# A change to a kernel

A Trainium2 kernel in raw Bass. Each change is traced through the code before it is run; then its result is given, and at the end why.

## The inputs

From the reference program:

~~~python
D_MODEL = 1024
BATCH = 1
SEQ = 512
DEPTH = 2
DEC_BATCH = 8
DEC_SEQ = 1
PAST_LEN = 1024
PAGE_SIZE = 128
HEAD_DIM = 64
ROT_DIM = HEAD_DIM // 4
ROPE_THETA = 500000.0
NSA_HEADS = 8
NSA_GROUPS = 2
NSA_HPG = NSA_HEADS // NSA_GROUPS
CMP_STRIDE = 16
CMP_BLOCK = 2 * CMP_STRIDE
SEL_BLOCK = 64
TOP_N = 16
WINDOW = 512
SB_HEADS = 4
FOX_HEADS = 4
FORGET_BIAS_INIT = 3.0
Q_BLOCK = 128
NSA_W = NSA_HEADS * HEAD_DIM
NSA_KV_W = NSA_GROUPS * HEAD_DIM
SB_W = SB_HEADS * HEAD_DIM
FOX_W = FOX_HEADS * HEAD_DIM
N_IN = NSA_W + 6 * NSA_KV_W + 3 * NSA_HEADS + 3 * SB_W + 3 * FOX_W + FOX_HEADS + 3 * D_MODEL
D_FF = ((8 * D_MODEL + 3 * 256 - 1) // (3 * 256)) * 256
SEL_FORCE_SCORE = 1.0e4
NEG_INF = -1.0e30
RMS_EPS = 1e-6
kernel_name = 'nsa_stickbreak_fox_hybrid_step'
~~~

The reference program's inputs, by name, type and shape:

~~~text
x_prompt: float32 [1, 512, 1024]
x_sample: float32 [8, 1, 1024]
cache_nsa_cmp_kv: float32 [2, 80, 128, 2, 2, 64]
cache_nsa_sel_kv: float32 [2, 80, 128, 2, 2, 64]
cache_sb_kv: float32 [2, 80, 128, 2, 4, 64]
cache_fox_kv: float32 [2, 80, 128, 2, 4, 64]
cache_fox_logf: float32 [2, 80, 128, 4]
state_nsa_win_kv: float32 [2, 8, 512, 2, 2, 64]
page_table: int32 [8, 8]
norm_mix_g: float32 [2, 1024]
norm_ffn_g: float32 [2, 1024]
norm_final_g: float32 [1024]
w_in: float32 [2, 1024, 5916]
b_forget: float32 [2, 4]
cmp_pos: float32 [2, 32, 64]
w_cmp_k: float32 [2, 2048, 64]
w_cmp_v: float32 [2, 2048, 64]
w_up_nsa: float32 [2, 512, 1024]
w_up_sb: float32 [2, 256, 1024]
w_up_fox: float32 [2, 256, 1024]
w_out: float32 [2, 1024, 1024]
w_ffn_gate: float32 [2, 1024, 2816]
w_ffn_up: float32 [2, 1024, 2816]
w_ffn_down: float32 [2, 2816, 1024]
~~~

## The kernel

This version passes the check below. Parts that the changes do not touch are left out, as marked.

~~~python
import concourse.bass as bass
from concourse import mybir
from contextlib import ExitStack
import numpy as np
P = 128
D = 1024
KD = D // P
SEQ, NS = 512, 8
T = SEQ + NS
H2 = T // 2
TT = SEQ // P
DEPTH = 2
PAST, PAGE = 1024, 128
NPG = PAST // PAGE
# ... lines 15 to 34 left out
NATV = (SELV, WINV, SBV, SBV + 1, FXV, FXV + 1)
# ... lines 36 to 57 left out
USLOTS = 6
NKU = UNITS.index(("selv", 0, 0))
KSTEPS = {"cmp": 2, "selk": 2, "wink": 1, "fxk": 2, "sbk": 2}
UT = (4, 5, 6, 7, 12, 13, 14, 15)
# ... lines 62 to 68 stand in the diff
STEPS = ([(("selk", b, 0), ("selk", b + 4, 0), j) for b in range(4) for j in range(2)]
         + [(("wink", b, 0), ("wink", b + 4, 0), 0) for b in range(4)]
         + [(("fxk", b, h), ("sbk", b, h), j) for b in range(NS) for h in range(2) for j in range(2)])
# ... lines 72 to 132 left out
def u_dmas(u):
    return {"cmp": 4, "selk": 8, "selv": 8, "wink": 1, "winv": 1}.get(u[0], 4)
# ... lines 135 to 141 stand in the diff
             kc_own=2, ck_ev=1, cvt_ps=1, cvt_ev=1,
             kt_ps=ksteps, kt_ev=ksteps, kt_ea=CMPT, cs_ps=16, cs_ev=8, cvs_ps=2, cvs_ev=2,
# ... lines 144 to 147 left out
             sc_ps=1, sc_nm=1, sc_exp=1, sc_p=1, pg_ps=1, drop=1, snew=3, s_ev=4, s_nm=3, s_exp=3, s_p=3,
             zt_ps=1, z_abs=1, z_sp=1, zc_ps=1, z_w=1, z_sum=1, dg=3,
# ... lines 150 to 156 stand in the diff
    ALU, ACT, AX = mybir.AluOpType, mybir.ActivationFunctionType, mybir.AxisListType
    PER = layer_counts()
    ctx = ExitStack()
    with ctx:
        def sb(name, shape, dt=f32):
            return ctx.enter_context(nc.sbuf_tensor(name, shape, dt))
        xT = sb("xT", [P, KD, T])
        hT = sb("hT", [P, KD, T])
        PT = sb("PT", [P, NT, T])
        ring = sb("ring", [P, RING, 4096])
        ARENA = 6500
        arena = sb("arena", [P, ARENA])
        units = sb("units", [P, USLOTS, 1024])
        vnat = sb("vnat", [P, len(NATV), TT, P])
# ... lines 171 to 191 left out
        posT = sb("posT", [P, DEPTH, STRIDE])
# ... lines 193 to 197 left out
        pc = sb("pc", [64, 64])
        pgb = sb("pgb", [64, 72])
# ... lines 200 to 205 stand in the diff
        ps = ctx.enter_context(nc.psum_tensor("ps", [P, 8, 512], f32))
        def ar(at, *shape):
            n = int(np.prod(shape))
            v = arena[:, at:at + n]
            if len(shape) == 1:
                return v
            names = "abcd"[:len(shape)]
            return v.rearrange(f"p ({' '.join(names)}) -> p {' '.join(names)}", **dict(zip(names, shape)))
        posn = ar(5120, DEPTH, P)[0:STRIDE]
        sq, rs, rinv = ar(0, 2, T), ar(2 * T, T), ar(3 * T, T)
# ... lines 216 to 223 left out
        SS, PTs, SW, PTw = ar(0, 1025), ar(1028, NPG, 64), ar(1544, 513), ar(2060, 4, 64)
        SF, PTf = ar(2320, 1025), ar(3348, NPG, 32)
        za, zsp, zw = ar(3604, 256), ar(3860, 256), ar(4116, NPG, 32)
        acc = ar(0, 256)
        ZS = arena[64:96, 0:1024]
        LFP = ar(4880, 512)[0:NS * NPG]
        KT = [ar(5396, 2, 512), ar(2320, 2, 512)]
        dg = ar(4372, 3, 64)[0:64]
# ... lines 232 to 246 stand in the diff
            return hT[:, 4 * (l // 2):4 * (l // 2) + 4, l % 2 * H2:(l % 2 + 1) * H2]
        def merged(l):
            first = UT[4 * (l // 2)]
            return PT[:, first:first + 4, l % 2 * H2:(l % 2 + 1) * H2]
# ... lines 251 to 256 stand in the diff
        def C(name, rows=P):
            a, n = CONST[name]
# ... lines 259 to 265 left out
        sems = {}
# ... lines 267 to 286 left out
        def at(eng, name, l, n):
            assert n >= 1, name
            return count(eng, l, PER[name], n + CREDIT.get(name, 0) + BASE.get(name, 0))
# ... lines 290 to 329 left out
        def half(ap):
            return ap.rearrange("p (h t) -> p h t", h=2)
        def pair(b):
            return ps[:, b:b + 2, 0:H2]
        block = ctx.enter_context(nc.Block())
        @block.sync
        def _(sp):
            dma = sp.dma_start
            dma(cst[:, :], A["consts"][:, 0:NKEEP]).then_inc(sems["const_in"], 16)
            dma(hT[:, :, :].rearrange("p a b -> p (a b)")[:, 0:NCONST - NKEEP], A["consts"][:, NKEEP:NCONST]).then_inc(sems["const_in"], 16)
            dma(ar(0, TT, D), A["x_prompt"][0].rearrange("(t p) d -> p t d", p=P)).then_inc(sems["const_in"], 16)
            dma(ar(TT * D, D)[0:NS], A["x_sample"].rearrange("b s d -> (b s) d")).then_inc(sems["const_in"], 16)
            with nc.allow_non_contiguous_dma(reason="norm gains and biases: a few kilobytes, once"):
# ... lines 343 to 345 left out
                dma(gam[:, 2 * DEPTH, :], A["norm_final_g"].rearrange("(k p) -> p k", p=P)).then_inc(sems["const_in"], 16)
# ... lines 347 to 398 left out
            def load_unit(l, n):
# ... lines 400 to 402 left out
                slot, sem = units[:, n % USLOTS, :], sems[f"u{n % USLOTS}"]
# ... lines 404 to 418 left out
                def free():
                    sp.wait_ge(sems[src[0]], at(sp, src[0], Layer(0 if m >= 0 else -1), src[1]))
                if kind == "fxk" and h == 1:
                    first = page(b * NPG)
# ... lines 423 to 432 left out
                else:
# ... lines 434 to 439 left out
                    first = page(b * NPG + h * k)
# ... lines 441 to 462 left out
            sp.wait_ge(sems["win_dma"], 16 * DEPTH)
        @block.tensor
        def _(pe):
            mm = nc.tensor.matmul
            def tp(o, i, n):
                return nc.tensor.transpose(o, i, ident[0:n, 0:n])
# ... lines 469 to 471 left out
            for k in range(KD):
                if k >= 2:
                    pe.wait_ge(sems["x_upd"], k - 1)
                for t in range(TT):
                    tp(ps[:, 2 * (k % 2), t * P:(t + 1) * P], ar(0, TT, D)[:, t, k * P:(k + 1) * P], P)
                tp(ps[:, 2 * (k % 2) + 1, 0:NS], ar(TT * D, D)[0:NS, k * P:(k + 1) * P], NS).then_inc(sems["xt_ps"], 1)
# ... lines 478 to 480 left out
            def norm(l, w):
                pe.wait_ge(sems["x_upd"], count(pe, l, PER["x_upd"], w * KD + KD - 2))
                for k in range(KD):
                    pe.wait_ge(sems["sq_ready"], at(pe, "sq_ready", l, w * KD + k + 1))
                    mm(ps[:, 0, 0:H2], C("ones")[:, 0:P], sq[:, k % 2, 0:H2], start=k == 0, stop=k == KD - 1)
                    mm(ps[:, 1, 0:H2], C("ones")[:, 0:P], sq[:, k % 2, H2:T], start=k == 0, stop=k == KD - 1).then_inc(sems["sq_used"], 1)
# ... lines 487 to 493 left out
            def project(l):
                def post(i):
                    pe.wait_ge(sems["proj_ev"], at(pe, "proj_ev", l, i + 1))
                    if i in ROPE:
# ... lines 498 to 503 left out
                        mm(ps[:, 5, 0:H2], rot, PT[:, i, H2:T], start=True, stop=True).then_inc(sems["rot_ps"], 1)
                def nat(i):
# ... lines 506 to 512 left out
                    for t in range(TT):
                        last = tp(ps[:, 6 + n % 2, t * P:(t + 1) * P], PT[:, i, t * P:(t + 1) * P], P)
                    last.then_inc(sems["nat_ps"], 1)
                for i in range(NT):
                    c = i // 4 if i < 8 else 2 if i < 10 else 3 + (i - 10) // 4
                    w = weights_in(pe, l, ("in", c)).rearrange("p (k n) -> p k n", k=KD)
# ... lines 519 to 529 stand in the diff
                        for t in range(TT):
                            for k in range(KD):
                                mm(ps[:, 5, 264 + 28 * t:292 + 28 * t], hT[:, k, t * P:(t + 1) * P], w[:, k, 256:284], start=k == 0, stop=k == KD - 1)
                        for k in range(KD):
                            last = mm(ps[0:NS, 4, 264:292], hT[:, k, SEQ:T], w[:, k, 256:284], start=k == 0, stop=k == KD - 1)
# ... lines 535 to 552 left out
            def compress(l):
# ... lines 554 to 585 left out
                for q in range(4):
# ... lines 587 to 593 left out
                    if q == 0:
                        pe.wait_ge(sems["ck_ev"], at(pe, "ck_ev", l, 1))
                        tp(ps[0:NCP, 1, 0:P], ckP[:, 1, 0:NCP], P).then_inc(sems["cvt_ps"], 1)
# ... lines 597 to 750 left out
            def score_s(l, i):
# ... lines 752 to 756 left out
                lo, hi = slice(0, 32), slice(32, 64)
                if kind == "fxk":
                    bank, first, qa, qb = 6 + h, b == 0 and j == 0, qf[:, j, b, :], qs[:, j, b, :]
                else:
                    bank, first, qa, qb = 6 + j, b == 0, qn[:, b, lo], qn[:, b + 4, hi]
# ... lines 762 to 848 left out
            def seven(l, g, w1, w2, ws, base, x, t, free):
                def product(bank, w, a, first=False):
                    for k in range(KD // 2):
                        last = mm(ps[:, bank, 0:H2], w[:, k, :], a[:, k, :], start=first and k == 0, stop=True, skip_group_check=True)
                    return last
                def ready(name, n):
                    pe.wait_ge(sems[name], at(pe, name, l, n))
                lo, hi = slice(0, P), slice(P, 2 * P)
                for q in range(2):
                    free("a", q)
                    product(3 * q, w1[q][:, :, lo], x(0), True).then_inc(sems["f_1"], 1)
                for q in range(2):
                    free("b", q)
                    product(3 * q + 1, w2[q][:, :, lo], x(2), True).then_inc(sems["f_11"], 1)
                for q in range(2):
                    ready("t_sum", base + 1)
                    ready("w_sum", 4 * (g + q) + 1)
                    free("d", q)
                    product(3 * q + 2, ws[q][0], t[0], True)
                for q in range(2):
                    ready("t_sum", base + 2)
                    ready("w_sum", 4 * (g + q) + 3)
                    ready("c_1", g + q + 1)
                    product(3 * q, ws[q][1], t[1]).then_inc(sems["f_u"], 1)
                for q in range(2):
                    ready("t_sum", base + 3)
                    ready("c_u", g + q + 1)
                    product(3 * q, ws[q][2], t[2]).then_inc(sems["f_22"], 1)
                for q in range(2):
                    ready("t_sum", base + 4)
                    ready("c_3", g + q + 1)
                    product(3 * q, w2[q][:, :, hi], t[3]).then_inc(sems["f_21"], 1)
                for q in range(2):
                    ready("w_sum", 4 * (g + q) + 4)
                    ready("d_22", g + q + 1)
                    product(3 * q + 2, ws[q][3], x(3)).then_inc(sems["f_12"], 1)
            def merge(l):
# ... lines 886 to 893 left out
                for hf in range(2):
# ... lines 895 to 905 left out
                    for br in range(3):
                        w1, w2 = halves(weights_in(pe, l, ("mg", hf, br)), KD)
                        i = 3 * hf + br
                        def free(bank, q):
# ... lines 910 to 920 left out
                for hf in range(2):
                    w1, w2 = halves(weights_in(pe, l, ("out", hf)), KD)
                    def free(bank, q):
                        if hf:
                            pe.wait_ge(sems["x_upd"], at(pe, "x_upd", l, (1 if bank == "a" else 3) + q))
# ... lines 926 to 928 left out
                        elif bank == "b":
                            wait("u_ready", 8)
                            wait("d_11", 2 * NMG - 1 + q)
                        else:
                            wait("d_12", 2 * NMG - 1 + q)
                    seven(l, 2 * (NMG + hf), w1, w2, [[MS[q][0], MS[q][1], w1[q][:, :, P:2 * P], MS[q][2]] for q in range(2)], 4, merged, OT_, free)
            def ffn(l):
                lo, hi = slice(0, P), slice(P, 2 * P)
# ... lines 937 to 958 stand in the diff
                        if m >= 1:
                            pe.wait_ge(sems[name], at(pe, name, l, m))
                    w1, w2 = (weights_in(pe, l, ("down", n, h))[:, 0:NK * 256].rearrange("p (k n) -> p k n", k=NK) if not h else
                              ring[:, CHUNKS.index(("down", n, h)) % RING, 0:NK * 256].rearrange("p (k n) -> p k n", k=NK) for h in range(2))
                    got("r_7", n)
                    if n == 0:
                        pe.wait_ge(sems["hid"], at(pe, "hid", l, 4 * (NK // 2 + 1)))
                    long(a, w1[:, :, lo], hidden(0)).then_inc(sems["p_1"], 1)
                    weights_in(pe, l, ("down", n, 1))
                    got("r_2", n)
# ... lines 969 to 992 stand in the diff
                project(l)
                compress(l)
                attend(l)
                merge(l)
                norm(l, 1)
# ... lines 998 to 1015 stand in the diff
                    if k >= 2:
# ... lines 1017 to 1023 stand in the diff
                         SBK: ("sb", 0), SBK + 1: ("sb", P), SBV: ("sb", 256), SBV + 1: ("sb", 256 + P),
                         FXK: ("fox", 0), FXK + 1: ("fox", P), FXV: ("fox", 256), FXV + 1: ("fox", 256 + P)}
                def store(n):
                    t = NAT[n]
                    act.wait_ge(sems["nat_ev"], at(act, "nat_ev", l, n + 1))
                    src = vnat[:, NATV.index(t), :, :] if t in NATV else rows(knat[:, NATK.index(t), :])
# ... lines 1030 to 1038 left out
                def gates():
                    act.wait_ge(sems["gate_ev"], at(act, "gate_ev", l, 1))
                    fn(gnat[:, :, 0:24], gnat[:, :, 0:24], ACT.Sigmoid)
                    fn(gsmp[:, 0:24], gsmp[:, 0:24], ACT.Sigmoid).then_inc(sems["gate_sig"], 1)
                    fn(lft[:, :, :], lfn[:, :, :], ACT.Abs)
                    fn(lfst[:, :], lfs[:, :], ACT.Abs).then_inc(sems["lf_abs"], 1)
# ... lines 1045 to 1048 left out
                    fn(lfst[:, :], lfst[:, :], ACT.Ln, bias=1.0).then_inc(sems["lf_ln"], 1)
                stored = 0
                for i in range(NT):
                    act.wait_ge(sems["proj_ps"], at(act, "proj_ps", l, i + 1))
                    fn(half(PT[:, i, :]), pair(2 * (i % 2)), ACT.Copy, scale=SCALE if i in QTILES else 1.0).then_inc(sems["proj_ev"], 1)
# ... lines 1054 to 1094 left out
            def link(ins):
                acts[0] += 1
                ins.then_inc(sems["act_chain"], 1)
                act.wait_ge(sems["act_chain"], count(act, layer[0], ACT_CHAIN, acts[0]))
# ... lines 1099 to 1107 left out
            def turn(l, n, hh):
# ... lines 1109 to 1114 left out
                if SOFT[u][1] == "cmp":
                    fn(PTb[0:NCP, 0, 0, i * P:(i + 1) * P], ps[0:NCP, 2, 0:P], ACT.Copy).then_inc(sems["pt_ev_a"], 1)
# ... lines 1117 to 1119 left out
            def values(l, u):
                idx, br = SOFT[u]
                if br in ("win", "fox"):
                    act.wait_ge(sems["pv_done"], at(act, "pv_done", l, 2 * u + 2))
                    fn(PT[:, idx if idx < 4 else FXQ + idx - 4, 0:SEQ], ps[:, 3, :], ACT.Copy).then_inc(sems["o_ev"], 1)
            zp = ps[:, 0:3, :].rearrange("p b c -> p (b c)")[:, 0:1280]
            def stick(l, hd):
# ... lines 1127 to 1133 left out
                fn(zt, zt, ACT.Ln, bias=1.0).then_inc(sems["sb_ln"], 1)
            def behind(l, hd):
# ... lines 1136 to 1138 left out
                fn(wb, zp, ACT.Exp).then_inc(sems["sb_w"], 1)
# ... lines 1140 to 1151 left out
            def zs(l, part):
# ... lines 1153 to 1157 left out
                elif part == 3:
                    act.wait_ge(sems["z_sum"], at(act, "z_sum", l, 1))
                    fn(zw[:, :, :].rearrange("p j c -> p (j c)"), za, ACT.Exp).then_inc(sems["z_w"], 1)
# ... lines 1161 to 1164 left out
            def merge(l):
                for hf in range(2):
                    for m in range(12):
# ... lines 1168 to 1170 left out
                        fn(half(UP[:, m, :]), pair(2 * ((m + 3 * hf) % 4)), ACT.Copy).then_inc(sems["mt_ev"], 1)
                    for br in range(3):
                        i = 3 * hf + br
                        def copies(name, made, f, t):
                            for q in range(2):
# ... lines 1176 to 1178 left out
                                fn(MG[:, q, f, t * H2:(t + 1) * H2], ps[:, 3 * q, 0:H2], ACT.Copy).then_inc(sems[made], 1)
                        def sigmoid(name, f, t):
                            for q in range(2):
                                to = MG[:, q, f, t * H2:(t + 1) * H2]
                                act.wait_ge(sems[name], at(act, name, l, 2 * i + q + 1))
                                fn(to, ps[:, 3 * q, 0:H2] if name == "f_21" else to, ACT.Sigmoid).then_inc(sems["sig"], 1)
# ... lines 1185 to 1191 left out
            def ffn(l):
                def copies(name, j, made, m):
                    for q in range(2):
                        act.wait_ge(sems[name], at(act, name, l, (0 if name in ("d_11", "d_12") else 2 * NOUT) + 2 * (NMG + j) + q + 1))
                        fn(FT[:, (m, (4, 5, None, 6)[m])[q]], ps[:, 3 * q, 0:H2], ACT.Copy).then_inc(sems[made], 1)
                def silu(name, j, m):
                    act.wait_ge(sems[name], at(act, name, l, (0 if name in ("d_11", "d_12") else 2 * NOUT) + 2 * (NMG + j) + 1))
                    fn(FT[:, m], ps[:, 0, 0:H2] if name == "f_21" else FT[:, m], ACT.Silu).then_inc(sems["silu"], 1)
                for j in range(NF // 2):
                    if j:
                        act.wait_ge(sems["hid"], at(act, "hid", l, 4 * j))
# ... lines 1203 to 1221 left out
            act.wait_ge(sems["y_ev"], KD)
            act.dma_start(out["y_prompt"][0].rearrange("(t p) d -> p t d", p=P), PT[:, 0:8, :].rearrange("p a b -> p (a b)")[:, 0:4096]
                          .rearrange("p (t d) -> p t d", t=TT)).then_inc(sems["y_dma"], 16)
            act.dma_start(out["y_sample"].rearrange("b s d -> (b s) d"), PT[0:NS, 8:10, :].rearrange("p a b -> p (a b)")[:, 0:D]).then_inc(sems["y_dma"], 16)
            act.wait_ge(sems["y_dma"], 32)
            act.wait_ge(sems["out_dma"], DEPTH * PER["out_dma"])
        @block.gpsimd
        def _(pool):
            with pool.Fori(0, DEPTH) as i0:
# ... lines 1231 to 1246 left out
                lo, hi = slice(0, P), slice(P, 2 * P)
                for i, ch in enumerate([("mg", hf, br) for hf in range(2) for br in range(3)] + [("out", hf) for hf in range(2)]):
                    w = weights_in(pool, l, ch).rearrange("p (k q n) -> p k q n", k=KD, q=2)
                    for q in range(2):
                        g = 2 * i + q
                        a11, a12, a21, a22 = (w[:, 0:4, q, lo], w[:, 4:8, q, lo], w[:, 0:4, q, hi], w[:, 4:8, q, hi])
                        s1, s2, s4 = MS[q]
# ... lines 1254 to 1258 left out
                        tt(s1, a21, a22, ALU.add).then_inc(sems["w_sum"], 1)
                        pool.wait_ge(sems["w_sum"], at(pool, "w_sum", l, 4 * g + 1))
                        apart(pool)
                        tt(a21, a11, a21, ALU.subtract).then_inc(sems["w_sum"], 1)
                        tt(s2, s1, a11, ALU.subtract).then_inc(sems["w_sum"], 1)
                        pool.wait_ge(sems["w_sum"], at(pool, "w_sum", l, 4 * g + 3))
                        apart(pool)
                        if i:
                            pool.wait_ge(sems["f_12"], at(pool, "f_12", l, g - 1))
                            apart(pool)
                        tt(s4, a12, s2, ALU.subtract).then_inc(sems["w_sum"], 1)
                pool.wait_ge(sems["f_12"], at(pool, "f_12", l, 2 * (NMG + NOUT)))
                apart(pool)
                for j in range(NF // 2):
                    w = weights_in(pool, l, ("ffn", j)).rearrange("p (q k n) -> p q k n", q=2, k=KD)
# ... lines 1274 to 1282 stand in the diff
                        pool.wait_ge(sems["w_sum"], at(pool, "w_sum", l, 8 * (NMG + NOUT) + 4 * g + 1))
                        apart(pool)
                        tt(s2, s1, a11, ALU.subtract).then_inc(sems["w_sum"], 1)
                        pool.wait_ge(sems["w_sum"], at(pool, "w_sum", l, 8 * (NMG + NOUT) + 4 * g + 3))
                        apart(pool)
                        tt(s4, a12, s2, ALU.subtract).then_inc(sems["w_sum"], 1)
                for n in range(4):
                    w1, w2 = (weights_in(pool, l, ("down", n, h))[:, 0:NK * 256].rearrange("p (k n) -> p k n", k=NK) for h in range(2))
                    a11, a12, a21, a22 = w1[:, :, lo], w2[:, :, lo], w1[:, :, hi], w2[:, :, hi]
                    if n == 0:
                        pool.wait_ge(sems["f_12"], at(pool, "f_12", l, NG))
                    else:
                        pool.wait_ge(sems["p_7"], at(pool, "p_7", l, n))
                    apart(pool)
                    tt(DS[0], a21, a22, ALU.add).then_inc(sems["dw_sum"], 1)
                    tt(DS[1], a11, a21, ALU.subtract).then_inc(sems["dw_sum"], 1)
                    pool.wait_ge(sems["dw_sum"], at(pool, "dw_sum", l, 4 * n + 1))
                    apart(pool)
                    tt(DS[2], DS[0], a11, ALU.subtract).then_inc(sems["dw_sum"], 1)
                    pool.wait_ge(sems["dw_sum"], at(pool, "dw_sum", l, 4 * n + 3))
                    apart(pool)
                    tt(DS[3], a12, DS[2], ALU.subtract).then_inc(sems["dw_sum"], 1)
        @block.vector
        def _(dve):
            v = nc.vector
            chain, layer = [0], [0]
            def link(ins):
                chain[0] += 1
                ins.then_inc(sems["dve_chain"], 1)
                dve.wait_ge(sems["dve_chain"], count(dve, layer[0], DVE_CHAIN, chain[0]))
            def own(ins, name, l, n):
                ins.then_inc(sems[name], 1)
                dve.wait_ge(sems[name], at(dve, name, l, n))
# ... lines 1316 to 1318 left out
            last = v.tensor_copy(maskb[:, P:4 * P], hT[:, :, :].rearrange("p a b -> p (a b)")[:, 0:3 * P])
# ... lines 1320 to 1324 left out
            for k in range(KD):
                dve.wait_ge(sems["xt_ps"], k + 1)
                v.tensor_copy(xT[:, k, 0:SEQ], ps[:, 2 * (k % 2), :])
                v.tensor_copy(xT[:, k, SEQ:T], ps[:, 2 * (k % 2) + 1, 0:NS]).then_inc(sems["x_upd"], 1)
# ... lines 1329 to 1339 stand in the diff
                    dve.wait_ge(sems["proj_ev"], at(dve, "proj_ev", l, i + 1))
                    dve.wait_ge(sems["rot_ps"], at(dve, "rot_ps", l, r + 1))
                    v.tensor_tensor(half(ropet), pair(4), half(C("sin")), ALU.mult)
                    link(v.tensor_tensor(PT[:, i, :], PT[:, i, :], C("cos"), ALU.mult))
                    v.tensor_tensor(PT[:, i, :], PT[:, i, :], ropet, ALU.add).then_inc(sems["rope_done"], 1)
                def nat(i):
                    n = NAT.index(i)
                    dve.wait_ge(sems["nat_ps"], at(dve, "nat_ps", l, n + 1))
                    dst = vnat[:, NATV.index(i), :, :].rearrange("p t c -> p (t c)") if i in NATV else knat[:, NATK.index(i), :]
# ... lines 1349 to 1372 left out
                v.scalar_tensor_tensor(lfs[:, :], lfs[:, :], 0.0, lfst[:, :], ALU.min, ALU.subtract).then_inc(sems["lf_done"], 1)
# ... lines 1374 to 1384 left out
                v.tensor_scalar(ncum[:, :], ps[0:4, 4, :], -1.0, None, ALU.mult).then_inc(sems["cum_ev"], 1)
# ... lines 1386 to 1425 left out
            def weigh(l, n):
# ... lines 1427 to 1435 left out
                v.reciprocal(rr[:, b, :], sm[:, b, :]).then_inc(sems["rr_ready"], 1)
# ... lines 1437 to 1455 left out
            def sc(l, part):
                if part == 0:
                    dve.wait_ge(sems["sc_ps"], at(dve, "sc_ps", l, 1))
                    v.tensor_reduce(s1[:, 0:1], ps[0:64, 5, 64:64 + NCS], AX.X, ALU.max, negate=True).then_inc(sems["sc_nm"], 1)
                elif part == 1:
# ... lines 1461 to 1463 left out
                    v.tensor_scalar(pc[:, 0:NCS], pc[:, 0:NCS], s1[:, 2:3], None, ALU.mult).then_inc(sems["sc_p"], 1)
# ... lines 1465 to 1501 left out
            def soft(l, i):
# ... lines 1503 to 1514 left out
                v.tensor_reduce(s1[0:rows, c:c + 1], S[0:rows], AX.X, ALU.max, negate=True).then_inc(sems["s_nm"], 1)
            def weigh_s(l, i):
# ... lines 1517 to 1523 left out
                v.tensor_scalar(dg[0:rows, i, 0:rows], ident[0:rows, 0:rows], S[0:rows, n:n + 1], None, ALU.mult).then_inc(sems["dg"], 1)
# ... lines 1525 to 1534 left out
            def value_s(l, b, h):
# ... lines 1536 to 1539 left out
                for rows, c0, w, new in ((slice(0, 64), P * (b // 4), P, b % 4 == 0), (slice(64, 128), 0, 256, b == 0)):
                    o, mine, to = ps[rows, 4 + 3 * (b % 2), 0:w], C("mine")[rows, b:b + 1], acc[rows, c0:c0 + w]
# ... lines 1542 to 1546 left out
            def attend(l):
# ... lines 1548 to 1552 left out
                for g in range(G):
                    r = slice(g * DH, (g + 1) * DH)
                    for t in range(4):
                        v.tensor_copy(PT[r, t, SEQ:T], ps[r, 6, g * 4 + t:g * 4 + t + 57:8])
                    for f in range(2):
                        v.tensor_copy(PT[r, FXQ + f, SEQ:T], ps[r, 6, 64 + f * 16 + g:64 + f * 16 + g + 15:2])
                        last = v.tensor_copy(PT[r, SBQ + f, SEQ:T], ps[r, 6, 96 + f * 16 + g:96 + f * 16 + g + 15:2])
# ... lines 1560 to 1565 stand in the diff
            def merge(l):
                sums(l, 0, quarter, MT)
                a, b, d = ([ps[:, 3 * q + i, 0:H2] for q in range(2)] for i in range(3))
                for hf in range(2):
                    for br in range(3):
                        i = 3 * hf + br
                        def add(name, copied, bank, f, t, made):
                            for q in range(2):
                                to = MG[:, q, f, t * H2:(t + 1) * H2]
                                dve.wait_ge(sems[name], at(dve, name, l, 2 * i + q + 1))
                                dve.wait_ge(sems[copied], at(dve, copied, l, 2 * i + q + 1))
                                v.tensor_tensor(to, to, bank[q], ALU.add).then_inc(sems[made], 1)
                        def mult(f):
                            for q in range(2):
# ... lines 1580 to 1583 left out
                                if br == 0:
                                    dve.wait_ge(sems["mt_ev"], at(dve, "mt_ev", l, 12 * hf + c + 1))
                                    v.tensor_tensor(u, sg, up, ALU.mult).then_inc(sems["mul"], 1)
# ... lines 1587 to 1600 left out
                for hf in range(2):
                    g = 2 * (NMG + hf)
                    def add(name, t, h, bank, to, n=None):
                        for q in range(2):
# ... lines 1605 to 1610 left out
                            if to:
                                last.then_inc(sems[to], 1)
                    add("f_1", 0, 0, a, "c_1")
                    add("f_11", 0, 0, b, None, "c_1")
                    add("f_u", 0, 1, a, "c_u")
                    add("f_22", 1, 1, a, "c_3")
# ... lines 1617 to 1625 stand in the diff
                    def mult(m, other, name):
                        i = (0, 3, 2, 1).index(m)
                        dve.wait_ge(sems["silu"], at(dve, "silu", l, 4 * j + i + 1))
                        dve.wait_ge(sems[name], at(dve, name, l, {"d_11": 2 * NMG, "d_12": 2 * NMG}.get(name, 2 * (NMG + NOUT)) + 2 * j + 2))
                        v.tensor_tensor(PT[:, 2 * j + m // 2, m % 2 * H2:(m % 2 + 1) * H2], FT[:, m], other, ALU.mult).then_inc(sems["hid"], 1)
                    for q in range(2):
                        dve.wait_ge(sems["f_11"], at(dve, "f_11", l, 2 * (NMG + NOUT + j) + q + 1))
                        dve.wait_ge(sems["c_1"], at(dve, "c_1", l, 2 * (NMG + NOUT + j) + q + 1))
                        v.tensor_tensor(c11[q], c11[q], b[q], ALU.add).then_inc(sems["d_11"], 1)
                    for q in range(2):
                        dve.wait_ge(sems["c_3"], at(dve, "c_3", l, 2 * (NMG + NOUT + j) + q + 1))
                        v.tensor_tensor(c22[q], c22[q], d[q], ALU.add).then_inc(sems["d_22"], 1)
                    mult(0, c11[1], "d_11")
                    mult(3, c22[1], "d_22")
                    mult(2, a[1], "f_21")
                    for q in range(2):
                        dve.wait_ge(sems["f_12"], at(dve, "f_12", l, 2 * (NMG + NOUT + j) + q + 1))
                        v.tensor_tensor(c12[q], c12[q], d[q], ALU.add).then_inc(sems["d_12"], 1)
                    mult(1, c12[1], "d_12")
# ... lines 1645 to 1656 stand in the diff
                    def add(x, bank):
                        return v.tensor_tensor(x, x, bank, ALU.add)
                    dve.wait_ge(sems["p_1"], at(dve, "p_1", l, n + 1))
                    own(add(x11, a), "r_1", l, n + 1)
                    dve.wait_ge(sems["p_2"], at(dve, "p_2", l, n + 1))
                    add(x11, b).then_inc(sems["r_2"], 1)
                    dve.wait_ge(sems["p_6"], at(dve, "p_6", l, n + 1))
                    own(add(x12, a), "r_u", l, n + 1)
                    dve.wait_ge(sems["p_3"], at(dve, "p_3", l, n + 1))
                    own(add(x12, e), "r_3", l, n + 1)
                    add(x12, d).then_inc(sems["x_upd"], 1)
                    dve.wait_ge(sems["p_7"], at(dve, "p_7", l, n + 1))
                    add(x22, a)
                    own(add(x21, a), "r_7", l, n + 1)
                    add(x22, d).then_inc(sems["r_d"], 1)
                    dve.wait_ge(sems["p_4"], at(dve, "p_4", l, n + 1))
                    add(x21, f).then_inc(sems["x_upd"], 1)
            with dve.Fori(0, DEPTH) as i:
                l = layer[0] = in_layers(dve, i)
                v.tensor_copy(gl[:, :, :], gam[:, bass.ds(2 * i, 2), :])
                v.tensor_copy(posL[:, :], posT[:, bass.ds(i, 1), :].rearrange("p a c -> p (a c)"))
                link(v.tensor_copy(bfl[:, :], bfb[:, bass.ds(i, 1), :].rearrange("p a c -> p (a c)")))
                norm(l, 0, lambda k: gl[:, 0, k:k + 1])
                project(l)
# ... lines 1681 to 1687 stand in the diff
            chain[0] = 0
            norm(DEPTH, 0, lambda k: gam[:, 2 * DEPTH, k:k + 1])
            yp = PT[:, 0:8, :].rearrange("p a b -> p (a b)")[:, 0:4096].rearrange("p (t d) -> p t d", t=TT)
# ... lines 1691 to 1698 stand in the diff
        c, n = CONST[name]
        t[0:a.shape[0], c:c + n] = a.reshape(a.shape[0], n)
# ... lines 1701 to 1756 left out
~~~

## The check

Each version is built for the chip and then run in the instruction-level simulator with its race detector on. The run must end, and the outputs must be finite and agree with the reference within bounds. A version can fail by a data race, a semaphore race, a deadlock, NaN or inf, wrong values, a read of memory that it has not written, or a refusal by the build. The simulator fills memory that was never written with NaN and refuses most reads of bytes that still belong to an earlier tile.

## Change 1, to the kernel above

~~~diff
--- before.py
+++ after.py
@@ -62,7 +62,7 @@
 OUT_DONE = (1, 3, 0, 2, 5, 7, 4, 6)
 NMG, NOUT = 6, 2
 NG = 2 * (NMG + NOUT) + NF
-ACT_CHAIN, DVE_CHAIN = 12, 86
+ACT_CHAIN, DVE_CHAIN = 12, 88
 PAIRS = [("nsa", t) for t in range(4)] + [("fox", 0), ("fox", 1)]
 SOFT = [(p, br) for p in range(4) for br in ("cmp", "sel", "win")] + [(4, "fox"), (5, "fox")]
 ITEMS = [(u, i) for u in range(len(SOFT)) for i in range(TT)]
@@ -135,7 +135,7 @@
 def layer_counts():
     items = len(ITEMS)
     ksteps = CMPT + len(TURNS)
-    c = dict(sq_ready=2 * KD, sq_used=2 * KD, rs_ready=2, h_ready=2 * KD, x_upd=2 * KD,
+    c = dict(sq_ready=2 * KD, sq_used=2 * KD, rs_ready=4, h_ready=4 * KD, x_upd=2 * KD,
              proj_ps=NT, proj_ev=NT, rot_ps=len(ROPE), rope_done=len(ROPE), nat_ps=len(NAT), nat_ev=len(NAT),
              new_ps=1, new_ev=1, gate_ps=1, gate_ev=1, gate_sig=1, lf_abs=1, lf_ln=1, lf_done=1, cum_ps=1, cum_ev=1,
              sig_dma=32, lf_in=16 * NS * NPG, out_dma=16 * (len(NAT) + len(STORED) + 2), q_ev=1, new_ready=1,
@@ -150,7 +150,7 @@
              v_sel=2 * NS, v_fox=2 * NS, v_sb=2 * NS, acc_up=NS, so_ps=1, so_ev=1,
              mt_ps=24, mt_ev=24, sig=48, mul=24, u_ready=8, t_sum=12, w_sum=4 * NG,
              f_1=NG, f_11=NG, f_u=NG, f_22=NG, f_21=NG, f_12=NG, c_1=NG, c_u=NG, c_3=NG, d_11=NG - 4, d_22=NG, d_12=NG - 4, silu=2 * NF, hid=2 * NF,
-             t_down=9, dw_sum=16, p_1=4, p_2=4, p_6=4, p_3=4, p_7=4, p_4=4, r_1=4, r_2=4, r_u=4, r_3=4, r_7=4, r_d=4)
+             t1_down=6, t23_down=12, t4_down=1, dw_sum=16, p_1=4, p_2=4, p_6=4, p_3=4, p_7=4, p_4=4, r_1=4, r_2=4, r_u=4, r_3=4, r_7=4, r_d=4)
     return c
 def build(nc, A, out):
     f32, bf16, i32 = mybir.dt.float32, mybir.dt.bfloat16, mybir.dt.int32
@@ -200,6 +200,7 @@
         s1 = sb("s1", [64, 32])
         pgt = sb("pgt", [1, NS * NPG], i32)
         epsb = sb("epsb", [P, 1])
+        root = sb("root", [P, 1])
         gl = sb("gl", [P, 2, KD])
         posL = sb("posL", [P, STRIDE])
         bfl = sb("bfl", [P, 4])
@@ -232,15 +233,17 @@
         DM, pcT, t17 = ar(4564, 160)[0:NS], ar(4724, 64)[0:64], ar(4788, 4, 20)[0:64]
         UP = ar(0, 12, T)
         FT = ar(0, 7, H2)
-        BT = ar(2080, 4, KD // 2, H2)
         WS = [units[:, :, :].rearrange("p a b -> p (a b)")[:, 2048 * i:2048 * (i + 1)].rearrange("p (s k n) -> p s k n", s=4, k=KD // 2)
-              for i in range(3)]
+              for i in range(2)]
         allunits, allvnat = (units[:, :, :].rearrange("p a b -> p (a b)"), vnat[:, :, :, :].rearrange("p a b c -> p (a b c)"))
         MG = allvnat[:, 0:8 * H2].rearrange("p (q f t) -> p q f t", q=2, f=2)
         NK = NF // 2
-        DT = [v.rearrange("p (k t) -> p k t", k=NK) for v in
-              (vnat[:, :, :, :].rearrange("p a b c -> p (a b c)")[:, 0:NK * H2], hT[:, :, :].rearrange("p a b -> p (a b)")[:, 0:NK * H2], ar(2080, NK * H2))]
-        DS = [units[:, :, :].rearrange("p a b -> p (a b)")[:, 1408 * i:1408 * (i + 1)].rearrange("p (k n) -> p k n", k=NK) for i in range(4)]
+        def by_k(v):
+            return v.rearrange("p (k t) -> p k t", t=H2)
+        U0, V0, H0 = units[:, :, :].rearrange("p a b -> p (a b)"), vnat[:, :, :, :].rearrange("p a b c -> p (a b c)"), hT[:, :, :].rearrange("p a b -> p (a b)")
+        D1, D4 = by_k(V0[:, 0:NK * H2]), by_k(ar(2080, NK * H2))
+        D2 = [by_k(U0[:, 4096:4096 + 7 * H2])[:, k] for k in range(7)] + [by_k(ar(5200, 4 * H2))[:, k] for k in range(4)]
+        DS = [space[:, 1408 * i:1408 * (i + 1)].rearrange("p (k n) -> p k n", k=NK) for space in (U0, H0) for i in range(2)]
         def hidden(l):
             return PT[:, NK * (l // 2):NK * (l // 2) + NK, l % 2 * H2:(l % 2 + 1) * H2]
         def quarter(l):
@@ -251,6 +254,7 @@
         def three(space, in_place):
             t = [space[:, 4 * H2 * i:4 * H2 * (i + 1)].rearrange("p (k t) -> p k t", k=4) for i in range(3)]
             return [t[0], t[1], in_place, t[2]]
+        BT = three(arena[:, 2080:2080 + 12 * H2], quarter(1))
         MT, OT_ = three(allunits, quarter(1)), three(hT[:, :, :].rearrange("p a b -> p (a b)"), merged(1))
         MS = [[(allunits[:, 3120 + 512 * i:3632 + 512 * i] if i < 5 else allvnat[:, 8 * H2:8 * H2 + 512]).rearrange("p (k n) -> p k n", k=4)
                for i in range(3 * q, 3 * q + 3)] for q in range(2)]
@@ -519,11 +523,13 @@
                     j = i - (0, 4, 8, 10, 14, 18)[c]
                     if i >= 2:
                         pe.wait_ge(sems["proj_ev"], at(pe, "proj_ev", l, i - 1))
-                    for k in range(KD):
-                        if i == 0:
-                            pe.wait_ge(sems["h_ready"], at(pe, "h_ready", l, k + 1))
+                    for k in range(KD if i else 0):
                         mm(ps[:, 2 * (i % 2), 0:H2], w[:, k, j * P:(j + 1) * P], hT[:, k, 0:H2], start=k == 0, stop=k == KD - 1)
                         last = mm(ps[:, 2 * (i % 2) + 1, 0:H2], w[:, k, j * P:(j + 1) * P], hT[:, k, H2:T], start=k == 0, stop=k == KD - 1)
+                    for t in range(2 if i == 0 else 0):
+                        for k in range(KD):
+                            pe.wait_ge(sems["h_ready"], at(pe, "h_ready", l, t * KD + k + 1))
+                            last = mm(ps[:, t, 0:H2], w[:, k, 0:P], hT[:, k, t * H2:(t + 1) * H2], start=k == 0, stop=k == KD - 1)
                     last.then_inc(sems["proj_ps"], 1)
                     if i == WINV:
                         pe.wait_ge(sems["rope_done"], at(pe, "rope_done", l, ROPE.index(WINK)))
@@ -937,22 +943,24 @@
                 for j in range(NF // 2):
                     w = weights_in(pe, l, ("ffn", j)).rearrange("p (q k n) -> p q k n", q=2, k=KD)
                     w1, w2 = [w[:, q, 0:KD // 2] for q in range(2)], [w[:, q, KD // 2:KD] for q in range(2)]
-                    ws = [[WS[(2 * j + q) % 3][:, i] for i in (0, 2, 1, 3)] for q in range(2)]
+                    ws = [[WS[(2 * j + q) % 2][:, i] for i in (0, 2, 1, 3)] for q in range(2)]
                     def free(bank, q):
                         if j == 0:
+                            if bank == "b":
+                                pe.wait_ge(sems["rs_ready"], at(pe, "rs_ready", l, 4))
                             if bank != "d":
-                                pe.wait_ge(sems["h_ready"], at(pe, "h_ready", l, KD + (KD // 2 if bank == "a" else KD)))
+                                pe.wait_ge(sems["h_ready"], at(pe, "h_ready", l, 2 * KD + (KD // 2 if bank == "a" else KD)))
                         elif bank == "a":
                             name, n = (("silu", 4 * (j - 1) + 3), ("hid", 4 * (j - 1) + 3))[q]
                             pe.wait_ge(sems[name], at(pe, name, l, n))
                         else:
                             name = {"b": "d_11", "d": "d_12"}[bank]
                             pe.wait_ge(sems[name], at(pe, name, l, 2 * (NMG + j - 1) + q + 1))
-                    seven(l, 2 * (NMG + NOUT + j), w1, w2, ws, 8, quarter, [BT[:, i] for i in range(4)], free)
+                    seven(l, 2 * (NMG + NOUT + j), w1, w2, ws, 8, quarter, BT, free)
                 a, b, d, e, f = 6, 7, 2, 3, 4
                 def long(bank, w, x, first=True):
                     for k in range(NK):
-                        last = mm(ps[:, bank, 0:H2], w[:, k, :], x[:, k, :], start=first and k == 0, stop=True, skip_group_check=True)
+                        last = mm(ps[:, bank, 0:H2], w[:, k, :], x[k] if x is D2 else x[:, k, :], start=first and k == 0, stop=True, skip_group_check=True)
                     return last
                 for n in range(4):
                     def got(name, m):
@@ -969,24 +977,24 @@
                     if n == 0:
                         pe.wait_ge(sems["hid"], at(pe, "hid", l, 2 * NF))
                     long(b, w2[:, :, lo], hidden(2)).then_inc(sems["p_2"], 1)
-                    got("t_down", 6)
+                    got("t1_down", 6)
                     got("dw_sum", 4 * n + 1)
                     got("r_d", n)
-                    long(d, DS[0], DT[0])
-                    got("t_down", 7)
+                    long(d, DS[0], D1)
+                    got("t23_down", 11)
                     got("dw_sum", 4 * n + 3)
                     got("r_1", n + 1)
-                    long(a, DS[2], DT[1], False).then_inc(sems["p_6"], 1)
+                    long(a, DS[2], D2, False).then_inc(sems["p_6"], 1)
                     got("dw_sum", 4 * n + 4)
                     got("r_3", n)
                     long(e, DS[3], hidden(3)).then_inc(sems["p_3"], 1)
-                    got("t_down", 8)
+                    got("t23_down", 12)
                     got("r_u", n + 1)
                     long(a, DS[1], hidden(1), False).then_inc(sems["p_7"], 1)
-                    got("t_down", 9)
+                    got("t4_down", 1)
                     if n:
                         pe.wait_ge(sems["x_upd"], at(pe, "x_upd", l, KD + 2 * n))
-                    long(f, w2[:, :, hi], DT[2]).then_inc(sems["p_4"], 1)
+                    long(f, w2[:, :, hi], D4).then_inc(sems["p_4"], 1)
             with pe.Fori(0, DEPTH) as i:
                 l = in_layers(pe, i)
                 norm(l, 0)
@@ -998,18 +1006,19 @@
                 ffn(l)
             norm(DEPTH, 0)
             for k in range(KD):
-                pe.wait_ge(sems["h_ready"], at(pe, "h_ready", DEPTH, k + 1))
+                pe.wait_ge(sems["h_ready"], at(pe, "h_ready", DEPTH, KD + k + 1))
                 if k >= 2:
                     pe.wait_ge(sems["y_ev"], k - 1)
                 for t in range(TT):
-                    tp(ps[:, 4 + 2 * (k % 2), t * P:(t + 1) * P], hT[:, k, t * P:(t + 1) * P], P)
-                tp(ps[0:NS, 5 + 2 * (k % 2), 0:P], hT[:, k, SEQ:T], P).then_inc(sems["y_ps"], 1)
+                    tp(ps[:, 2 + 2 * (k % 2), t * P:(t + 1) * P], hT[:, k, t * P:(t + 1) * P], P)
+                tp(ps[0:NS, 3 + 2 * (k % 2), 0:P], hT[:, k, SEQ:T], P).then_inc(sems["y_ps"], 1)
         @block.scalar
         def _(act):
             fn = nc.scalar.activation
             act.wait_ge(sems["const_ok"], 1)
             act.wait_ge(sems["init_z"], 2)
             def norm(l, w):
+                fn(root[:, :], epsb[:, :], ACT.Sqrt)
                 for k in range(KD):
                     act.wait_ge(sems["x_upd"], at(act, "x_upd", l, k + 1)) if w else act.wait_ge(sems["x_upd"], count(act, l, PER["x_upd"], k + 1))
                     tile = OUT_DONE[k] if w else k
@@ -1017,7 +1026,8 @@
                         act.wait_ge(sems["sq_used"], at(act, "sq_used", l, w * KD + k - 1))
                     fn(sq[:, k % 2, :], xT[:, tile, :], ACT.Square).then_inc(sems["sq_ready"], 1)
                 act.wait_ge(sems["sq_used"], at(act, "sq_used", l, (w + 1) * KD))
-                fn(half(rs), pair(0), ACT.Sqrt, bias=epsb[:, 0:1], scale=1.0 / D).then_inc(sems["rs_ready"], 1)
+                for t in range(2):
+                    fn(rs[:, t * H2:(t + 1) * H2], ps[:, t, 0:H2], ACT.Sqrt, bias=epsb[:, 0:1], scale=1.0 / D).then_inc(sems["rs_ready"], 1)
             def project(l):
                 rows = lambda a: a.rearrange("p (t c) -> p t c", t=TT)
                 names = {CMPK: ("cmp", 0), CMPV: ("cmp", P), SELK: ("sel", 0), SELV: ("sel", P), WINK: ("win", 0), WINV: ("win", P),
@@ -1274,9 +1284,9 @@
                     for q in range(2):
                         g = 2 * j + q
                         a11, a12, a21, a22 = (w[:, q, 0:4, lo], w[:, q, 4:8, lo], w[:, q, 0:4, hi], w[:, q, 4:8, hi])
-                        s1, s3, s2, s4 = (WS[g % 3][:, i] for i in range(4))
-                        if g >= 3:
-                            pool.wait_ge(sems["f_12"], at(pool, "f_12", l, 2 * (NMG + NOUT) + g - 2))
+                        s1, s3, s2, s4 = (WS[g % 2][:, i] for i in range(4))
+                        if g >= 2:
+                            pool.wait_ge(sems["f_12"], at(pool, "f_12", l, 2 * (NMG + NOUT) + g - 1))
                         apart(pool)
                         tt(s1, a21, a22, ALU.add).then_inc(sems["w_sum"], 1)
                         tt(s3, a11, a21, ALU.subtract).then_inc(sems["w_sum"], 1)
@@ -1329,11 +1339,15 @@
             dve.wait_ge(sems["post_ps"], 1)
             v.tensor_copy(posT[:, :, :], ps[:, 4, 0:DEPTH * STRIDE].rearrange("p (l c) -> p l c", l=DEPTH)).then_inc(sems["init_z"], 1)
             dve.wait_ge(sems["init_z"], 2)
-            def norm(l, w, g):
-                dve.wait_ge(sems["rs_ready"], at(dve, "rs_ready", l, w + 1))
-                link(v.reciprocal(rinv, rs))
-                for k in range(KD):
-                    v.scalar_tensor_tensor(hT[:, k, :], xT[:, k, :], g(k), rinv, ALU.mult, ALU.mult).then_inc(sems["h_ready"], 1)
+            def norm(l, w, g, amid=lambda: None):
+                for t in range(2):
+                    dve.wait_ge(sems["rs_ready"], at(dve, "rs_ready", l, 2 * w + t + 1))
+                    link(v.reciprocal(ps[:, 6 + t, 0:H2], rs[:, t * H2:(t + 1) * H2]))
+                    for k in range(KD):
+                        to = slice(t * H2, (t + 1) * H2)
+                        v.scalar_tensor_tensor(hT[:, k, to], xT[:, k, to], g(k), ps[:, 6 + t, 0:H2], ALU.mult, ALU.mult).then_inc(sems["h_ready"], 1)
+                        if t and k == KD // 2 - 1:
+                            amid()
             def project(l):
                 def rope(i):
                     r = ROPE.index(i)
@@ -1560,6 +1574,8 @@
                 last.then_inc(sems["so_ev"], 1)
             def sums(l, base, x, t):
                 own(v.tensor_tensor(t[0], x(1), x(0), ALU.subtract), "t_sum", l, base + 1)
+                later_sums(l, base, x, t)
+            def later_sums(l, base, x, t):
                 v.tensor_tensor(t[1], x(3), t[0], ALU.subtract).then_inc(sems["t_sum"], 1)
                 own(v.tensor_tensor(t[2], x(3), x(1), ALU.subtract), "t_sum", l, base + 3)
                 v.tensor_tensor(t[3], x(2), t[1], ALU.subtract).then_inc(sems["t_sum"], 1)
@@ -1617,9 +1633,13 @@
                     add(None, 1, 1, d, "d_22", "c_3")
                     add("f_21", 1, 0, a, "x_upd")
                     add("f_12", 0, 1, d, "x_upd", "c_u")
+            def first_sum(l):
+                dve.wait_ge(sems["h_ready"], at(dve, "h_ready", l, 3 * KD + KD // 2))
+                v.tensor_tensor(BT[0], quarter(1), quarter(0), ALU.subtract).then_inc(sems["t_sum"], 1)
             def ffn(l):
-                dve.wait_ge(sems["h_ready"], at(dve, "h_ready", l, 2 * KD))
-                sums(l, 8, quarter, [BT[:, i] for i in range(4)])
+                dve.wait_ge(sems["h_ready"], at(dve, "h_ready", l, 4 * KD))
+                dve.wait_ge(sems["t_sum"], at(dve, "t_sum", l, 9))
+                later_sums(l, 8, quarter, BT)
                 for j in range(NF // 2):
                     a, b, d = ([ps[:, 3 * q + i, 0:H2] for q in range(2)] for i in range(3))
                     c11, c12, c22 = ((FT[:, i], FT[:, i2]) for i, i2 in ((0, 4), (1, 5), (3, 6)))
@@ -1645,12 +1665,20 @@
                     if j <= NK // 2:
                         dve.wait_ge(sems["hid"], at(dve, "hid", l, 4 * (j + 1)))
                         k = slice(2 * j, min(2 * j + 2, NK))
-                        v.tensor_tensor(DT[0][:, k], hidden(1)[:, k], hidden(0)[:, k], ALU.subtract).then_inc(sems["t_down"], 1)
+                        v.tensor_tensor(D1[:, k], hidden(1)[:, k], hidden(0)[:, k], ALU.subtract).then_inc(sems["t1_down"], 1)
+                    if j >= NK // 2:
+                        k = slice(max(2 * j - NK, 0), 2 * j - NK + 2)
+                        n = k.stop - k.start
+                        d2 = units[:, :, :].rearrange("p a b -> p (a b)")[:, 4096 + k.start * H2:] if k.start < 7 else ar(5200 + (k.start - 7) * H2, n * H2)
+                        done = 2 * (j - NK // 2)
+                        dve.wait_ge(sems["hid"], at(dve, "hid", l, 4 * (j + 1)))
+                        dve.wait_ge(sems["t1_down"], at(dve, "t1_down", l, 6))
+                        own(v.tensor_tensor(by_k(d2[:, 0:n * H2]), hidden(3)[:, k], D1[:, k], ALU.subtract), "t23_down", l, done + 1)
+                        v.tensor_tensor(hidden(1)[:, k], hidden(3)[:, k], hidden(1)[:, k], ALU.subtract).then_inc(sems["t23_down"], 1)
                 dve.wait_ge(sems["hid"], at(dve, "hid", l, 2 * NF))
-                dve.wait_ge(sems["t_down"], at(dve, "t_down", l, 6))
-                v.tensor_tensor(DT[1], hidden(3), DT[0], ALU.subtract).then_inc(sems["t_down"], 1)
-                own(v.tensor_tensor(hidden(1), hidden(3), hidden(1), ALU.subtract), "t_down", l, 8)
-                v.tensor_tensor(DT[2], hidden(2), DT[1], ALU.subtract).then_inc(sems["t_down"], 1)
+                dve.wait_ge(sems["t23_down"], at(dve, "t23_down", l, 12))
+                v.tensor_tensor(D4[:, 0:7], hidden(2)[:, 0:7], by_k(U0[:, 4096:4096 + 7 * H2]), ALU.subtract)
+                v.tensor_tensor(D4[:, 7:11], hidden(2)[:, 7:11], by_k(ar(5200, 4 * H2)), ALU.subtract).then_inc(sems["t4_down"], 1)
                 a, b, d, e, f = (ps[:, i, 0:H2] for i in (6, 7, 2, 3, 4))
                 for n in range(4):
                     x11, x12, x21, x22 = (xT[:, 2 * n + c, t * H2:(t + 1) * H2] for c in range(2) for t in range(2))
@@ -1681,7 +1709,7 @@
                 compress(l)
                 attend(l)
                 merge(l)
-                norm(l, 1, lambda k: gl[:, 1, k:k + 1])
+                norm(l, 1, lambda k: gl[:, 1, k:k + 1], lambda: first_sum(l))
                 ffn(l)
             assert chain[0] == DVE_CHAIN, chain
             layer[0] = DEPTH
@@ -1691,8 +1719,8 @@
             ysm = PT[0:NS, 8:10, :].rearrange("p a b -> p (a b)")[:, 0:D]
             for k in range(KD):
                 dve.wait_ge(sems["y_ps"], k + 1)
-                v.tensor_copy(yp[:, :, k * P:(k + 1) * P], ps[:, 4 + 2 * (k % 2), :].rearrange("p (t c) -> p t c", t=TT))
-                v.tensor_copy(ysm[:, k * P:(k + 1) * P], ps[0:NS, 5 + 2 * (k % 2), 0:P]).then_inc(sems["y_ev"], 1)
+                v.tensor_copy(yp[:, :, k * P:(k + 1) * P], ps[:, 2 + 2 * (k % 2), :].rearrange("p (t c) -> p t c", t=TT))
+                v.tensor_copy(ysm[:, k * P:(k + 1) * P], ps[0:NS, 3 + 2 * (k % 2), 0:P]).then_inc(sems["y_ev"], 1)
 def constants():
     t = np.zeros((P, NCONST), np.float32)
     def put(name, a):
~~~

### Trace

1. Hunks in order.
   - `DVE_CHAIN` goes from 86 to 88.
   - `rs_ready` becomes 4 and `h_ready` 4*KD; `t_down` becomes `t1_down=6, t23_down=12, t4_down=1`.
   - A `root` tile of one column is added.
   - `WS` drops to two slots, `DT` becomes `D1, D2, D4`, and `DS` splits over units and hT.
   - `BT` comes from `three(...)` at arena 2080, with one member in place.
   - PE tile 0 of `project` runs by halves. PE `ffn` gets new waits and operands. The final transposes move to banks 2 to 5.
   - ACT gets a dummy Sqrt and two half Sqrts.
   - Pool takes `WS[g % 2]`.
   - DVE `norm` works by halves with the reciprocal in banks 6 and 7. `first_sum`, `later_sums` and the streamed down sums are new.

2. Sizes. H2 = 260, T = 520, KD = 8. D_FF is 11*256 = 2816, so NF = 22 and NK = 11. Each layer has two norms of two links where there were two of one, so 86 + 2 = 88, as the assert needs.

3. Norm counts. ACT increments `rs_ready` per half: norm 0 gives 1, 2 and norm 1 gives 3, 4. DVE waits for `2 * w + t + 1`, the same numbers. `h_ready` runs 1..8, 9..16, then 17..24, 25..32. The last norm uses 1, 2 and 1..16 of layer DEPTH. They agree.

4. Is `v.reciprocal(ps[:, 6 + t, 0:H2], rs[...])` legal, and is it read after it lands? The output is fp32 in PSUM, which the PSUM page of the Trainium skill allows VectorE. The reading `scalar_tensor_tensor` has xT and the gain in SBUF and one PSUM tensor, so the one-PSUM-input limit holds. `link` waits on the semaphore before the read.

5. Who else is in banks 6 and 7? In norm 0, PE's `nat` writes them, but tile 0 of `project` waits up to `h_ready` 16 first, after every DVE read. In norm 1 the last user was the `mt_ev` copy on ACT, earlier on the engine that raises `rs_ready`. `seven` uses 3*q..3*q+2, so 0..5. The down pass writes bank 6 only after `hid` 24. At the next layer DVE itself has waited `p_7` and `p_4`. No collision.

6. Can PE overwrite bank 0 or 1 while ACT still takes its Sqrt? In `project`, t=0 waits `h_ready` 1, which needs the half-0 Sqrt; t=1 waits 9, which needs the half-1 one. The output `ps[:, t, 0:H2]` is the pair that ACT copies for i = 0. In `ffn`, bank "a" waits 2*8+4 = 20, after `rs_ready` 3. Bank 1 is written under "b", where `at(pe, "rs_ready", l, 4)` is waited. That added wait is what closes the bank-1 case.

7. Operands of `seven` at j = 0. `x(0)` is hT chunks 0..3, half 0, ready at 20. `x(2)` is chunks 4..7, half 0, ready at 24, and "b" waits 3*8 = 24. `x(3)` comes last, after `t_sum` 12. `first_sum` runs at t=1, k=3, when the count is 16+8+4 = 28, exactly its wait, so DVE does not block itself. It reads quarters 1 and 0, both written by then, and raises `t_sum` to 9. `later_sums` waits 9 and brings 10, 11, 12.

8. In-place member: `BT[2]` is `quarter(1)`. `x(1)` is read by t[0], waited on as 9, then overwritten by t[2] = x(3)-x(1). PE never takes `x(1)` as a plain operand, only x(0), x(2), x(3). BT fills 2080..5200 of the arena.

9. FT over rs: `FT[4]` is 1040..1300, rs half 0. ACT writes it after `f_1`, hence after `h_ready` 20 and the half-0 reciprocal. `FT[5]` is rs half 1, written only after `f_u`, which needs `t_sum` 10, hence `h_ready` 32. rs half 1 was consumed before then.

10. Two-slot WS. For g = 2 Pool waits `f_12` 16+1, the product of g = 0. For g = 21 it waits 16+20, that of g = 19. PE for g needs pieces up to those of g + 1, and for these Pool waits only for the `f_12` of g - 1, so no cycle arises. WS ends at column 4096.

11. Streamed sums, by hand. `D1` at j = 0..5 gives 6 increments; the last slice is 10..11. `D2` at j = 5 takes k 0..1; j = 6, 1..3; j = 7, 3..5; j = 8, 5..7; j = 9, 7..9; j = 10, 9..11. The split at 7 falls on a slice edge. `done+1` is 1, 3, .., 11, and each trip ends on an even count, 12 at last. Units columns are 4096..5916 of 6144; arena columns 5200..6240 of 6500.

12. Is the data there? `hidden(3)` chunk 2j-10 is PT tile 2j+1, half 1, covered by `hid` 4*(j+1). `D1` is covered by `t1_down` 6, which at j = 5 was just issued. The in-place `hidden(1)` write follows the waited `D2` write and the finished `D1`. PE reads `D2` after `t23_down` 11 and `hidden(1)` after 12.

13. D4 at 2080..4940 overlies BT. Its writer waits `hid` 44, whose last `mult` follows `f_12`, after the last BT product. Its first half carries no increment, yet the second follows it on VectorE, a FIFO queue by the Trainium skill, and `t4_down` is on the second. DVE waits 12 before reading D2.

14. Does Pool's `DS[2]`, `DS[3]` in hT clobber live h? Pool waits `f_12` NG = 38, the last product, and DVE's last hT read was t_sum 12, before `f_21`. For n ≥ 1 it waits `p_7` n, after `p_6` and `p_3` have read them. The next norm 0 rewrites hT after DVE waited `p_4`.

15. Next-layer writers over D2. The unit loads' free sources are left out. The former `DS[3]` lay in slots 4 and 5 and was read until `p_3`; D2 is read until `p_6`, which PE issues earlier, and matmuls complete in order. `LFP` (4880..5392) meets D2, but the old `DT[2]` reached 4940 and was read until `p_4`. KT holds PE results of the next layer. The loads' exact waits cannot be read.

16. ACT's dummy Sqrt reads `epsb`. Its fill is left out; Pool's and ACT's printed starts do not write it, and ACT waits `init_z` 2, which DVE's final setup copy raises. `root` has no reader.

17. Final transposes: banks 2, 3 for even k and 4, 5 for odd, and DVE reads the same. Their wait, `KD + k + 1`, covers both halves of chunk k. Bank 7 stays DVE's meanwhile.

18. Weighing: no printed line leads to a fault. The riskiest new access is D2 in units and arena; `t23_down` closes its reads. Residual doubt rests with the unseen loads and a semaphore table. The forecast is a pass.

Verdict before the run: it passes the check (chance of passing: 86 in 100).

### Result

The version passed the check. It also gave the right result on a Trainium2 chip.

## Why change 1 passed

A near version failed with a data race:

~~~text
PsumBankConflict: PSUM bank conflict (core 0): PE WRITE(ps) and the earlier DVE READ(ps) both use PSUM bank 7, partitions 0-31, and nothing orders them: the earlier instruction is DVE instruction #1753 and engine PE is only synchronized with DVE instructions through #1747.
[cut]
~~~

From that version to this one:

~~~diff
--- before.py
+++ after.py
@@ -1011,6 +1011,6 @@
                     pe.wait_ge(sems["y_ev"], k - 1)
                 for t in range(TT):
-                    tp(ps[:, 4 + 2 * (k % 2), t * P:(t + 1) * P], hT[:, k, t * P:(t + 1) * P], P)
-                tp(ps[0:NS, 5 + 2 * (k % 2), 0:P], hT[:, k, SEQ:T], P).then_inc(sems["y_ps"], 1)
+                    tp(ps[:, 2 + 2 * (k % 2), t * P:(t + 1) * P], hT[:, k, t * P:(t + 1) * P], P)
+                tp(ps[0:NS, 3 + 2 * (k % 2), 0:P], hT[:, k, SEQ:T], P).then_inc(sems["y_ps"], 1)
         @block.scalar
         def _(act):
@@ -1720,6 +1720,6 @@
             for k in range(KD):
                 dve.wait_ge(sems["y_ps"], k + 1)
-                v.tensor_copy(yp[:, :, k * P:(k + 1) * P], ps[:, 4 + 2 * (k % 2), :].rearrange("p (t c) -> p t c", t=TT))
-                v.tensor_copy(ysm[:, k * P:(k + 1) * P], ps[0:NS, 5 + 2 * (k % 2), 0:P]).then_inc(sems["y_ev"], 1)
+                v.tensor_copy(yp[:, :, k * P:(k + 1) * P], ps[:, 2 + 2 * (k % 2), :].rearrange("p (t c) -> p t c", t=TT))
+                v.tensor_copy(ysm[:, k * P:(k + 1) * P], ps[0:NS, 3 + 2 * (k % 2), 0:P]).then_inc(sems["y_ev"], 1)
 def constants():
     t = np.zeros((P, NCONST), np.float32)
~~~

The change keeps the reciprocal in PSUM: `v.reciprocal(ps[:, 6 + t, 0:H2], ...)`. In the final norm, VectorE reads bank 7 for all eight chunks of half 1, raising `h_ready` from 8 to 16. The final transposes wait only for `KD + k + 1`, one chunk at a time. So at k = 1 PE may start at `h_ready` 10, while VectorE still has six reads of bank 7 to make; the `y_ev` wait begins only at k = 2.

The near version wrote that chunk's sample transpose to `ps[0:NS, 5 + 2 * (k % 2), 0:P]`, bank 7. The message names a PE write and an earlier DVE read of bank 7, partitions 0-31, which fits those NS = 8 rows. PE is synchronized through #1747 and the read is #1753: six apart, likely chunks 1 and 7. Bank 6 was safe, since its last read raised `h_ready` 8.

The version that passes uses `2 + 2 * (k % 2)` and `3 + 2 * (k % 2)`, banks 2 to 5, with the VectorE copies moved alike. The old banks were safe in the kernel before the change because the reciprocal lay in SBUF, in `rinv`.

The rule is the message's, and the PSUM page of the Trainium skill states it too: two engines on one bank and quadrant need an order.

The trace in hindsight. Step 17 decided it: transposes in banks 2 to 5, "Bank 7 stays DVE's meanwhile". It did not run k = 1 against the six remaining reads, nor name the earlier users of banks 2 to 5; the printed down pass has VectorE itself read 2, 3 and 4 before the final norm. Step 18 ranked D2 as riskiest, while the near version broke at bank 7. Steps 9, 15 and 16 leaned on left-out lines: the ACT copies, the unit loads' waits and the fill of `epsb`. Step 13 took the order of two VectorE writes from its FIFO queue. The pass settles these doubts for the simulator; on the chip, the result is reported right.

To carry over. When a scratch operand moves from SBUF into a PSUM bank, check each later PE write to that bank against the last read of the scratch, at every place that calls the shared helper; a wait per chunk does not cover the reads of the chunks after it.
